# A change to a kernel

A Trainium2 kernel in raw Bass. Each change is traced through the code before it is run; then its result is given, and at the end why.

## The inputs

From the reference program:

~~~python
D_MODEL = 1024
BATCH = 1
SEQ = 128
DEPTH = 1
DEC_BATCH = 1
DEC_SEQ = 256
PAST_LEN = 128
GRID_W = 64
EPS = 1e-6
GLA_HEADS = 4
GLA_DK = 64
GLA_DV = 128
GLA_GATE_RANK = 16
GLA_GATE_NORM = 16.0
GLA_CHUNK = 32
GLA_KEY_W = GLA_HEADS * GLA_DK
GLA_VAL_W = GLA_HEADS * GLA_DV
MLA_HEADS = 4
Q_LORA = 256
KV_LORA = 128
NOPE_DIM = 64
ROPE_DIM = 32
V_DIM = 128
QK_DIM = NOPE_DIM + ROPE_DIM
MLA_OUT_W = MLA_HEADS * V_DIM
ROPE_THETA = 10000.0
ATTN_BLOCK = 128
MIX_W = GLA_VAL_W + MLA_OUT_W
IN_WIDTHS = (GLA_KEY_W, GLA_KEY_W, GLA_VAL_W, GLA_VAL_W, GLA_GATE_RANK, GLA_GATE_RANK, Q_LORA, KV_LORA, ROPE_DIM)
D_IN = sum(IN_WIDTHS)
N_EXPERTS = 64
TOP_K = 8
N_GROUPS = 8
TOPK_GROUPS = 4
D_EXPERT = 256
ROUTED_SCALE = 2.5
MOE_BLOCK = 128
kernel_name = 'hybrid_gla_mla_moe_diffusion_step'
~~~

The reference program's inputs, by name, type and shape:

~~~text
x_prompt: float32 [1, 128, 1024]
x_sample: float32 [1, 256, 1024]
c: float32 [1, 1024]
state_gla_fwd: float32 [1, 1, 4, 64, 128]
state_gla_bwd: float32 [1, 1, 4, 64, 128]
cache_mla_ckv: float32 [1, 1, 128, 128]
cache_mla_krope: float32 [1, 1, 128, 32]
c_ctx: float32 [1024]
w_ada: float32 [1, 1024, 6144]
b_ada: float32 [1, 6144]
g_norm1: float32 [1, 1024]
g_norm2: float32 [1, 1024]
w_in: float32 [1, 1024, 1984]
w_gk_fwd: float32 [1, 16, 256]
b_gk_fwd: float32 [1, 256]
w_gk_bwd: float32 [1, 16, 256]
b_gk_bwd: float32 [1, 256]
g_gla_out: float32 [1, 128]
g_q_lora: float32 [1, 256]
w_uq: float32 [1, 256, 384]
g_kv_lora: float32 [1, 128]
w_ukv: float32 [1, 128, 768]
g_qk_q: float32 [1, 96]
g_qk_k: float32 [1, 96]
w_out: float32 [1, 1024, 1024]
w_router: float32 [1, 1024, 64]
b_router: float32 [1, 64]
w_exp_gate: float32 [1, 64, 1024, 256]
w_exp_up: float32 [1, 64, 1024, 256]
w_exp_down: float32 [1, 64, 256, 1024]
w_sh_gate: float32 [1, 1024, 256]
w_sh_up: float32 [1, 1024, 256]
w_sh_down: float32 [1, 256, 1024]
~~~

## The kernel

This version passes the check below. Parts that the changes do not touch are left out, as marked.

~~~python
from contextlib import ExitStack
import numpy as np
import concourse.bass as bass
from concourse import mybir
F32 = mybir.dt.float32
F32R = mybir.dt.float32r
BF16 = mybir.dt.bfloat16
I32 = mybir.dt.int32
ALU = mybir.AluOpType
ACT = mybir.ActivationFunctionType
AX = mybir.AxisListType
P = 128
D = 1024
NC = D // P
NT = 3
TOK = NT * P
EPS = 1e-6
GH, GDK, GDV = 4, 64, 128
MH, NOPE, ROPE, VD = 4, 64, 32, 128
QK = NOPE + ROPE
QL, KL = 256, 128
NE, NG, TOPG, TOPK, DE = 64, 8, 4, 8, 256
SCALE_OUT = 2.5
GATE_NORM = 16.0
# ... lines 25 to 37 stand in the diff
    before = (i[:, None] <= i[None, :]).astype(np.float32)
    after = (i[:, None] >= i[None, :]).astype(np.float32)
    strict = (i[:, None] < i[None, :]).astype(np.float32)
    half = ROPE // 4
    freq = THETA ** (-np.arange(half, dtype=np.float32) / half)
    pos = np.arange(2 * P)
    ang = np.stack([(pos // GRID_W)[:, None] * freq, (pos % GRID_W)[:, None] * freq], 1)
    ang = ang.astype(np.float32)
# ... lines 46 to 73 stand in the diff
for _n, _w in (("g_gla_out", GDV), ("g_q_lora", QL), ("g_kv_lora", KL), ("g_qk_q", QK), ("g_qk_k", QK), ("b_router", NE)):
# ... lines 75 to 80 stand in the diff
def build(nc, A, O):
    ctx = ExitStack()
    with ctx:
        base = (nc.sbuf_base + 63) // 64 * 64
        def at(name, off, shape, dt=F32):
            return nc.alloc_sbuf_tensor_at(name, shape, dt, offset=base + int(off * KB))
        def sem(name):
            return ctx.enter_context(nc.semaphore(name))
# ... lines 89 to 102 left out
        key = at("key", 58.875, [P, 4, MH, QK])
# ... lines 104 to 138 left out
        ident, strict, ones = (keep[:, k * P:(k + 1) * P] for k in range(3))
        slotrow = keep[:, 3 * P:3 * P + PAIR]
        TCW, o = {}, 0
        for n, (_, w) in CW.items():
# ... lines 143 to 145 left out
        def tc(n):
            return tconst[:, TCW[n][0]:TCW[n][0] + TCW[n][1]]
# ... lines 148 to 150 left out
        def sm(*shape):
            n = int(np.prod(shape))
            a = small[:, small_used[0]:small_used[0] + n]
            small_used[0] += n
            if len(shape) == 2:
                a = a.rearrange("p (a b) -> p a b", b=shape[1])
            if len(shape) == 3:
                a = a.rearrange("p (a b c) -> p a b c", b=shape[1], c=shape[2])
            return a
# ... lines 160 to 183 left out
        ps = ctx.enter_context(nc.psum_tensor("ps", [P, 8, 512], F32))
# ... lines 185 to 190 left out
        S = {n: sem(n) for n in names}
# ... lines 192 to 196 left out
        xtmp = at("xtmp", 118, [P, D])
        w_router = at("w_router", 122, [P, NC, NE])
        x1 = at("x1", 46, [P, NT, D])
        sq3 = at("sq3", 10, [P, D])
        g2row = at("g2row", 58, [P, D])
        h2 = at("h2", 34, [P, NT, D])
        h2T = at("h2T", 62, [P, NC, TOK])
# ... lines 204 to 232 stand in the diff
        gt2_dram = nc.dram_tensor("gt2_spill", [2, D], F32, kind="Internal").ap()
        rt_used = [0]
        def rtile(*shape):
# ... lines 236 to 242 stand in the diff
                a = a.rearrange("p (a b c) -> p a b c", b=shape[1], c=shape[2])
            return a
        score, select, weight, picked = (rtile(NT, NE) for _ in range(4))
        top2 = rtile(NT * NG, 8)
        gscore, grank, gmask = rtile(NT, NG), rtile(NT, NG), rtile(NT, NG)
        gcmp, gcmp2 = rtile(NT, NG, NG), rtile(NT, NG, NG)
# ... lines 249 to 265 stand in the diff
        S.update({n: sem(n) for n in names2})
        gu_in = [sem(f"gu_in{k}") for k in range(2)]
# ... lines 268 to 270 left out
        misc = (["ckvT"] + [f"z{k}" for k in range(4)] + ["cqT0", "cqT1"]
                + [f"kv{t}{n}" for t in range(4) for n in range(2)] + [f"qm{t}" for t in range(NT)]
                + [f"keyT{h}" for h in range(MH)] + [f"qryT{h}" for h in range(MH)]
# ... lines 274 to 280 stand in the diff
                + [f"g{t}" for t in range(NT)] + ["s0"] + [f"s{t}{h}" for t in (1, 2) for h in range(MH)]
                + [f"b{v}{s}{n}" for v in range(3) for s in range(2) for n in range(2)] + ["q0", "q1"]
# ... lines 283 to 285 left out
        def mbank(n, w=512):
            return ps[:, 5 + misc_no[n] % 3, 0:w]
# ... lines 288 to 291 left out
        def _(sp):
# ... lines 293 to 299 left out
            for c in range(4):
                sp.dma_start(ada1[:, c, :], w_ada[:, c, 0:2 * D]).then_inc(ada1_in[c], 16)
# ... lines 302 to 305 left out
            for c in range(4, NC):
                sp.wait_ge(S["ada1_used"], c - 3)
                sp.dma_start(ada1[:, c - 4, :], w_ada[:, c, 0:2 * D]).then_inc(ada1_in[c - 4], 16)
# ... lines 309 to 321 left out
            for k in range(NADA):
# ... lines 323 to 325 left out
                sp.dma_start(ada2[k % 2][:], w_ada[:, 2 * g:2 * g + 2, (2 + v) * D:(3 + v) * D]).then_inc(ada2_in[k % 2], 16)
                if k == 1:
                    sp.wait_ge(S["misc_done"], misc_no["z0"])
# ... lines 329 to 336 left out
            sp.wait_ge(S["misc_sb"], misc_no["U1"] + 1)
            for d, name in ((0, "new_fwd"), (1, "new_bwd")):
                sp.dma_start(O[name][0, 0].rearrange("(b h) k v -> (h k) b v", h=2), state1[:, d]).then_inc(S["out_done"], 16)
            sp.wait_ge(S["misc_done"], misc_no["o2"] + 1)
# ... lines 341 to 344 left out
            sp.dma_start(w_router[:], rows_pc(A["w_router"][0], NE)).then_inc(S["w_router_in"], 16)
            sp.wait_ge(S["proj_sb"], proj_no["q1"] + 1)
            sp.dma_start(gt2_dram, gtrow[:]).then_inc(S["gt2_out"], 16)
            def load_gu(half, experts):
                for j, e in enumerate(experts):
                    sp.dma_start(raw_gu[half][j][:, 0], gate_of(e)).then_inc(gu_in[half], 16)
                    sp.dma_start(raw_gu[half][j][:, 1], up_of(e)).then_inc(gu_in[half], 16)
            def load_dn(half, experts):
                for j, e in enumerate(experts):
                    sp.dma_start(raw_dn[half][j][:], down_of(e)).then_inc(dn_in[half], 16)
            def gate_of(e):
                return A["w_exp_gate"][0, e].rearrange("(p c) n -> p c n", c=NC)
            def up_of(e):
                return A["w_exp_up"][0, e].rearrange("(p c) n -> p c n", c=NC)
# ... lines 359 to 366 stand in the diff
            sp.dma_start(w_shgu[:, 1], rows_pc(A["w_sh_up"][0], DE)).then_inc(S["shgu_in"], 16)
            sp.dma_start(w_shd[:], A["w_sh_down"][0].rearrange("(p c) n -> p c n", c=2)).then_inc(S["shd_in"], 16)
            sp.dma_start(late[:], A["c_late"]).then_inc(S["late_in"], 16)
            for t in range(NT):
                sp.wait_ge(S["x1_ready"], t + 1)
# ... lines 372 to 385 stand in the diff
                    experts = experts_of(u + 2)
                    sp.wait_ge(S["up_done"], u + 1)
# ... lines 388 to 390 left out
            sp.wait_ge(S["gather_done"], 4 * n_pairs + 4)
# ... lines 392 to 402 left out
        def _(pe):
            def mm(out, l, r, first, last):
                return nc.tensor.matmul(out, l, r, start=first, stop=last)
            def open_misc(n):
                k = misc_no[n]
                if k >= 3:
                    pe.wait_ge(S["misc_sb"], k - 2)
                return mbank(n)
# ... lines 411 to 658 left out
            def shared_up(t):
                pe.wait_ge(S["shgu_in"], 32)
                o = open_misc(f"sg{t}")
                for c in range(NC):
                    last = mm(o, h2T[:, c, t * P:(t + 1) * P], w_shgu[:, :, c, :], c == 0, c == NC - 1)
                last.then_inc(S["misc_done"], 1)
            def shared_down(t):
                pe.wait_ge(S["shd_in"], 16)
                pe.wait_ge(S["sh_a_ready"], t + 1)
# ... lines 668 to 670 left out
                last.then_inc(S["misc_done"], 1)
                pe.wait_ge(S["misc_sb"], misc_no[f"sa{t}"] + 1)
                for n in range(2):
# ... lines 674 to 676 left out
                    last.then_inc(S["misc_done"], 1)
# ... lines 678 to 688 left out
            shared_up(0)
# ... lines 690 to 728 stand in the diff
                    for t in range(NT):
                        for h in (h2h, h2l):
                            last = mm(ps[:, 4 + q, cc * PAIR:(cc + 1) * PAIR], h[:, t, 2 * q + cc, :], pick[:, t, :],
                                      t == 0 and h is h2h, t == NT - 1 and h is h2l)
                last.then_inc(S["gather_done"], 1)
            def gate_slots(first):
                for k in range(2):
                    for t in range(NT):
# ... lines 737 to 743 stand in the diff
                for c in range(NC):
                    if half == 0 and c % 4 == 0:
# ... lines 746 to 754 stand in the diff
                pe.wait_ge(S["gated"], u + 2)
                pe.wait_ge(S["ast_ready"], u + 1)
                if half == 0:
                    pe.wait_ge(S["slots_done"], p + 1)
# ... lines 759 to 776 stand in the diff
                pe.wait_ge(S["place_ready"], i + 1)
                pe.wait_ge(S["yl_done"], 2 * i + 2)
                for k in ks:
# ... lines 780 to 782 left out
                    for z in range(2):
# ... lines 784 to 790 stand in the diff
            pe.wait_ge(S["h2s_ready"], 1)
            pe.wait_ge(S["misc_sb"], len(misc))
            pe.sem_inc(S["turned"], 1)
            pe.sem_inc(S["y_done"], 2)
            pe.wait_ge(S["pick_ready"], 1)
            for q in range(4):
# ... lines 797 to 810 stand in the diff
                pe.wait_ge(S["pick_ready"], p + 2)
                for q in range(4):
                    pe.wait_ge(S["acc_done"], 12 * p + 9 + q)
# ... lines 814 to 820 stand in the diff
            chain = [0]
            def own(i):
                chain[0] += 1
                i.then_inc(S["act_chain"], 1)
                act.wait_ge(S["act_chain"], chain[0])
# ... lines 826 to 831 left out
            def take(n, out, w=512, rowsn=P, scale=None):
                act.wait_ge(S["proj_done"], proj_no[n] + 1)
                i = pbank(n, w)[0:rowsn]
                if scale is None:
                    nc.scalar.copy(out, i).then_inc(S["proj_sb"], 1)
                else:
                    nc.scalar.mul(out, i, scale).then_inc(S["proj_sb"], 1)
# ... lines 839 to 844 left out
            act.sem_inc(S["rn_ln"], 1)
            root(v1, t1, r1)
            for c in range(NC):
                act.wait_ge(S["xT_done"], c + 1)
                nc.scalar.copy(hT[:, c, :], ps[:, 4 + c % 4, 0:TOK]).then_inc(S["xT_sb"], 1)
# ... lines 850 to 856 left out
            act.sem_inc(S["rn_ln"], 1)
# ... lines 858 to 860 left out
            act.wait_ge(S["misc_sb"], misc_no["z3"] + 1)
# ... lines 862 to 916 left out
            def scores_take(t):
                act.wait_ge(S["proj_done"], proj_no[f"r{t}"] + 1)
                nc.scalar.activation(score[:, t, :], pbank(f"r{t}", NE), ACT.Sigmoid).then_inc(S["score_ready"], 1)
                act.wait_ge(S["score_ready"], t + 1)
                act.sem_inc(S["proj_sb"], 1)
# ... lines 922 to 924 left out
            act.wait_ge(S["misc_done"], misc_no["wo21"] + 1)
# ... lines 926 to 931 left out
            act.wait_ge(S["misc_done"], misc_no["wo21"] + 1)
            for t in range(NT):
                nc.scalar.copy(h2h[:, t], h2[:, t].rearrange("p (j c) -> p c j", c=NC)).then_inc(S["h2h_ready"], 1)
            for t in range(NT):
                if t:
                    act.wait_ge(S["sh_a_ready"], t)
                act.wait_ge(S["misc_done"], misc_no[f"sg{t}"] + 1)
                nc.scalar.activation(sh_sil[:], mbank(f"sg{t}")[:, 0:DE], ACT.Silu).then_inc(S["sh_sil_ready"], 1)
            def silu(p, half):
# ... lines 941 to 943 left out
                nc.scalar.activation(sil[:], ps[:, 0, 0:DE], ACT.Silu).then_inc(S["silu_done"], 1)
            def take_turned(p, half):
# ... lines 946 to 948 left out
                nc.scalar.copy(ast[:].rearrange("p f s -> p (f s)"), ps[:, 3, 0:2 * P]).then_inc(S["ast_ready"], 1)
            def high_y(p, half):
                u = 2 * p + half
                act.wait_ge(S["scat_done"], 6 * u + 6)
                for n in range(2):
                    act.wait_ge(S["y_done"], 2 * u + n + 3)
                    nc.scalar.copy(ys[:, 0, n * 512:(n + 1) * 512], ps[:, 1 + n, :]).then_inc(S["yh_done"], 1)
            def tokens(p, q):
                act.wait_ge(S["gather_done"], 4 * p + q + 1)
                nc.scalar.copy(xs[:, 2 * q:2 * q + 2, :].rearrange("p c s -> p (c s)"), ps[:, 4 + q, :]).then_inc(S["xs_act"], 1)
            act.wait_ge(S["shared_done"], 1)
            act.sem_inc(S["ast_ready"], 1)
# ... lines 961 to 967 stand in the diff
                high_y(p, 0)
# ... lines 969 to 975 left out
        def _(dve):
            V = nc.vector
            chain = [0]
            def own(i):
                chain[0] += 1
                i.then_inc(S["dve_chain"], 1)
                dve.wait_ge(S["dve_chain"], chain[0])
# ... lines 983 to 990 left out
            def take(n):
                dve.wait_ge(S["misc_done"], misc_no[n] + 1)
                return mbank(n)
            def freed(i):
                i.then_inc(S["misc_sb"], 1)
            ada_next = [0]
            def ada(n=1):
                for _ in range(n):
# ... lines 999 to 1001 left out
                    if k % 4 == 3:
# ... lines 1003 to 1005 left out
                        V.tensor_tensor(m, m, ps[0:98, 4, :], ALU.add).then_inc(S["ada2_sb"], 1)
                    ada_next[0] += 1
            V.memset(ps[:, 0, :], 0.0).then_inc(S["bank0_zero"], 1)
# ... lines 1009 to 1216 left out
            dve.wait_ge(S["misc_sb"], misc_no["o2"] + 1)
# ... lines 1218 to 1221 left out
            V.tensor_scalar(vo, sso, 1.0 / GDV, EPS, ALU.mult, ALU.add).then_inc(S["rn_in"], 1)
# ... lines 1223 to 1232 left out
            def residual(t):
                s = min(t, 1)
                for n in range(2):
# ... lines 1236 to 1238 left out
                    dve.wait_ge(S["misc_sb"], misc_no[f"wo{t}{n}"] + 1)
                    last = V.tensor_tensor(x1[:, t, h], x1[:, t, h], xtmp[:, h], ALU.add)
                last.then_inc(S["x1_ready"], 1)
            def norm2(t):
# ... lines 1243 to 1245 left out
                V.tensor_scalar(v3[:, t:t + 1], ss3[:, t:t + 1], 1.0 / D, EPS, ALU.mult, ALU.add).then_inc(S["rn_in"], 1)
                root(v3[:, t:t + 1], t3[:, t:t + 1], r)
                own(V.scalar_tensor_tensor(h2[:, t], x1[:, t], r, mul2[:, s], ALU.mult, ALU.mult))
                V.tensor_tensor(h2[:, t], h2[:, t], add2[:, s], ALU.add).then_inc(S["h2_ready"], 1)
# ... lines 1250 to 1259 left out
            residual(2)
            norm2(2)
# ... lines 1262 to 1267 stand in the diff
                last = V.max(top2[:, k, :], select[:, k // NG, k % NG * 8:k % NG * 8 + 8])
            own(last)
            gs = gscore.rearrange("p t g -> p (t g)")
            own(V.tensor_tensor(gs.unsqueeze(2), top2[:, :, 0:1], top2[:, :, 1:2], ALU.add))
            other = gscore.unsqueeze(2).to_broadcast([P, NT, NG, NG])
            self_ = gscore.unsqueeze(3).to_broadcast([P, NT, NG, NG])
# ... lines 1274 to 1291 left out
            V.tensor_copy(maskb, picked).then_inc(S["mask_ready"], 1)
            own(V.tensor_tensor(weight, score, picked, ALU.mult))
            own(V.tensor_reduce(wsum, weight, AX.X, ALU.add))
            own(V.reciprocal(wsum, wsum))
            own(V.scalar_tensor_tensor(weight, weight, SCALE_OUT, wsum.unsqueeze(2).to_broadcast([P, NT, NE]), ALU.mult, ALU.mult))
            def shared_act(t):
                dve.wait_ge(S["sh_sil_ready"], t + 1)
                i = take(f"sg{t}")
# ... lines 1300 to 1350 stand in the diff
                if t:
                    dve.wait_ge(S["misc_done"], misc_no[f"sd{t - 1}1"] + 1)
                freed(V.tensor_copy(sh_aT[:].rearrange("p f j -> p (f j)"), i[:, 0:2 * P]))
                for n in range(2):
                    i = take(f"sd{t}{n}")
                    freed(V.tensor_copy(acc[:, t, n * 512:(n + 1) * 512], i))
            dve.wait_ge(S["misc_sb"], len(misc))
            dve.sem_inc(S["shared_done"], 1)
            dve.wait_ge(S["x1_out"], 16 * NT)
# ... lines 1360 to 1374 stand in the diff
            def places(k):
                V.tensor_scalar(place[:, k, :], token, gtok[:, k:k + 1], None, ALU.is_equal).then_inc(S["place_ready"], 1)
            def tokens(p, q):
                dve.wait_ge(S["gather_done"], 4 * p + q + 1)
                V.tensor_copy(xs[:, 2 * q:2 * q + 2, :].rearrange("p c s -> p (c s)"), ps[:, 4 + q, :]).then_inc(S["xs_dve"], 1)
# ... lines 1380 to 1385 left out
            def low_y(p, half):
                u = 2 * p + half
                for n in range(2):
                    dve.wait_ge(S["yh_done"], 2 * u + n + 1)
                    h = slice(n * 512, (n + 1) * 512)
                    V.tensor_tensor(ys[:, 1, h], ps[:, 1 + n, :], ys[:].bitcast(F32)[:, 0, h], ALU.subtract).then_inc(S["yl_done"], 1)
            def add_scattered(p, half):
                i = 2 * p + half
                for k in range(6):
                    dve.wait_ge(S["scat_done"], 6 * i + k + 1)
                    a = acc[:, k // 2, k % 2 * 512:(k % 2 + 1) * 512]
                    V.tensor_tensor(a, a, ps[:, 4 + (6 * half + k) % 4, :], ALU.add).then_inc(S["acc_done"], 1)
            dve.sem_inc(S["gated"], 1)
            dve.sem_inc(S["yl_done"], 2)
            picks(0)
            tokens(0, 1)
            tokens(0, 3)
# ... lines 1403 to 1409 stand in the diff
                gated(p, 0)
# ... lines 1411 to 1422 left out
            dve.wait_ge(S["acc_done"], 12 * n_pairs + 6)
            dve.wait_ge(S["tail_in"], 48)
            for t in range(NT):
                own(V.tensor_tensor(acc[:, t], acc[:, t], gt2[:, min(t, 1)], ALU.mult))
                V.tensor_tensor(x1b[:, t], x1b[:, t], acc[:, t], ALU.add).then_inc(S["y_ready"], 1)
        @block.gpsimd
        def _(pool):
# ... lines 1430 to 1442 left out
            pool.sem_inc(S["krope_ready"], 1)
# ... lines 1444 to 1460 left out
            pool.sem_inc(S["h2s_ready"], 1)
# ... lines 1462 to 1466 left out
def kernel(**inputs):
# ... lines 1468 to 1479 left out
    gates = _np.zeros((32, 2, 2, P), _np.float32)
# ... lines 1481 to 1495 left out
~~~

## The check

Each version is built for the chip and then run in the instruction-level simulator with its race detector on. The run must end, and the outputs must be finite and agree with the reference within bounds. A version can fail by a data race, a semaphore race, a deadlock, NaN or inf, wrong values, a read of memory that it has not written, or a refusal by the build. The simulator fills memory that was never written with NaN and refuses most reads of bytes that still belong to an earlier tile.

## Change 1, to the kernel above

~~~diff
--- before.py
+++ after.py
@@ -25,13 +25,17 @@
 GRID_W = 64
 THETA = 10000.0
 SLOT = 64
-TPU = P // SLOT
+QTR = 32
+QPU = P // QTR
 PAIR = 2 * P
-NTILE = 112
-NUNIT = NTILE // TPU
-TILES = NTILE + 2 * TPU
+WIDE = 14
+NMAIN = NE // 2
+NOVER = 56
+NUNIT = NMAIN + NOVER // 2
 UNITS = NUNIT + 2
-GCOL = 2 * TPU + 2
+NJOB = NE + NOVER
+QMAIN, QOVER = NMAIN * QPU, 2 * NOVER
+GCOL = 2 * QPU + 2
 def shape_constants():
     i = np.arange(P)
     ident = np.eye(P, dtype=np.float32)
@@ -46,28 +50,35 @@
     cos, sin = np.cos(ang), np.sin(ang)
     c = np.stack([cos, cos], 2).reshape(2, P, ROPE).transpose(1, 0, 2).reshape(P, 2 * ROPE)
     s = np.stack([-sin, sin], 2).reshape(2, P, ROPE).transpose(1, 0, 2).reshape(P, 2 * ROPE)
-    slot = np.broadcast_to((np.arange(PAIR) % SLOT).astype(np.float32), (P, PAIR))
+    slot = np.broadcast_to((np.arange(PAIR) % QTR).astype(np.float32), (P, PAIR))
     earlier = np.broadcast_to((np.arange(NG)[None, :] < np.arange(NG)[:, None]).reshape(1, NG * NG), (P, NG * NG))
-    over = np.broadcast_to(np.arange(NTILE).astype(np.float32), (P, NTILE))
+    over = np.broadcast_to(np.arange(NOVER).astype(np.float32), (P, NOVER))
     percol = np.arange(P)[:, None]
+    minus = np.broadcast_to(-np.arange(NE).astype(np.float32), (P, NE))
+    unit, quarter = np.arange(NMAIN)[:, None], np.arange(QPU)[None, :]
+    first = quarter < np.where(unit < WIDE, 3, 2)
+    rankof = np.broadcast_to(np.where(first, unit, NE - 1 - unit).reshape(1, -1), (P, QMAIN))
+    within = np.where(first, quarter, np.where(unit < WIDE, 0, quarter - 2)).reshape(1, -1)
+    qoff = np.broadcast_to(QTR * np.concatenate([within, (np.arange(QOVER) % 2)[None]], 1), (P, QMAIN + QOVER))
+    step = np.broadcast_to(SLOT * np.arange(TOK // SLOT), (P, TOK // SLOT))
+    four = np.broadcast_to(4 * np.arange(NOVER // 4), (P, NOVER // 4))
     token = np.broadcast_to((np.arange(TOK) + 1).astype(np.float32), (P, TOK))
-    mine = (i[:, None] // SLOT == (np.arange(2 * TPU) % TPU)[None, :]).astype(np.float32)
+    mine = (i[:, None] // QTR == (np.arange(2 * QPU) % QPU)[None, :]).astype(np.float32)
     number = i[:, None] + 1 + P * np.arange(NT)[None, :]
-    sel = np.zeros((P, 2, P), np.float32)
-    sel[0, 0] = sel[1, 1] = 1.0
     return np.ascontiguousarray(np.concatenate(
-        [ident, before, after, strict, c, s, slot, earlier, over, percol, sel.reshape(P, 2 * P),
-         np.ones((P, P)), token, mine, number], 1).astype(np.float32))
+        [ident, before, after, strict, c, s, slot, earlier, np.ones((P, P)), token, mine, number,
+         over, percol, minus, rankof, qoff, step, four], 1).astype(np.float32))
 CW = {}
 _o = 0
 for _n, _w in (("ident", P), ("before", P), ("after", P), ("strict", P), ("cos", 2 * ROPE), ("sin", 2 * ROPE),
-               ("slot", PAIR), ("earlier", NG * NG), ("over", NTILE), ("percol", 1), ("sel", 2 * P), ("ones", P),
-               ("token", TOK), ("mine", 2 * TPU), ("number", NT)):
+               ("slot", PAIR), ("earlier", NG * NG), ("ones", P), ("token", TOK), ("mine", 2 * QPU), ("number", NT),
+               ("over", NOVER), ("percol", 1), ("minus", NE), ("rankof", QMAIN), ("qoff", QMAIN + QOVER),
+               ("step", TOK // SLOT), ("four", NOVER // 4)):
     CW[_n] = (_o, _w)
     _o += _w
 CONST_W = _o
 KEEP = ("ident", "strict", "ones", "slot")
-LATE = ("token", "mine", "number")
+LATE = ("token", "mine", "number", "over", "percol", "minus", "rankof", "qoff", "step", "four")
 KEEP_W, LATE_W = (sum(CW[_n][1] for _n in _k) for _k in (KEEP, LATE))
 RW = {}
 _o = 0
@@ -75,6 +86,7 @@
     RW[_n] = (_o, _w)
     _o += _w
 ROW_W = _o
+RT_W = 3072
 KB = 1024
 def rows_pc(w, n):
     return w.rearrange("(p c) n -> p c n", c=NC)
@@ -204,29 +216,33 @@
         h2h = at("h2h", 10, [P, NT, NC, P], F32R)
         h2l = at("h2l", 22, [P, NT, NC, P], F32R)
         w_shgu = at("w_shgu", 156, [P, 2, NC, DE])
-        w_shd = at("w_shd", 172, [P, 2, D])
-        sh_sil = at("sh_sil", 180, [P, DE])
+        w_shd = at("w_shd", 174, [P, 2, D])
+        sh_sil = at("sh_sil", 61, [P, DE])
         sh_a = [at(f"sh_a{t}", 58 + t, [P, DE]) for t in range(NT)]
-        sh_aT = at("sh_aT", 181, [P, 2, P])
+        sh_aT = at("sh_aT", 74, [P, 2, P])
         acc = at("acc", 34, [P, NT, D])
-        rt = at("rt", 189, [P, 3300])
-        rtb = at("rtb", 202.25, [P, 3 * NE + 2 * P], BF16)
-        posj = at("posj", 5.5, [P, NT, TILES])
-        jobs = at("jobs", 7.75, [1, NTILE + 1], I32)
+        rt = at("rt", 190, [P, RT_W])
+        rtb = at("rtb", 202, [P, 3 * NE + 2 * P + NE + 2], BF16)
+        posq = at("posq", 5.5, [P, NT, UNITS * QPU])
+        jobs = at("jobs", 9.5, [1, NJOB + 1], I32)
         gmov = at("gmov", 182, [P, NT, UNITS, GCOL], F32R)
-        late = at("late", 187.25, [P, LATE_W])
+        late = at("late", 203.25, [P, LATE_W])
         raw_gu = [[at(f"raw_gu{k}{j}", 78 + 32 * k + 16 * j, [P, 2, NC, DE]) for j in range(2)] for k in range(2)]
         raw_dn = [[at(f"raw_dn{k}{j}", 142 + 16 * k + 8 * j, [P, 2, D]) for j in range(2)] for k in range(2)]
         xs = at("xs", 46, [P, NC, PAIR])
         ys = at("ys", 54, [P, 2, D], F32R)
-        pick = at("pick", 189, [P, NT, PAIR], F32R)
-        place = at("place", 192, [P, 2, TOK], F32R)
-        act_a = at("act_a", 195, [P, DE])
-        ast = at("ast", 196, [P, 2, P])
-        sil = at("sil", 197, [P, DE])
-        token = late[:, 0:TOK]
-        mine = late[:, TOK:TOK + 2 * TPU]
-        number = late[:, TOK + 2 * TPU:]
+        pick = at("pick", 190, [P, NT, PAIR], F32R)
+        place = at("place", 193, [P, 2, TOK], F32R)
+        act_a = at("act_a", 196, [P, DE])
+        ast = at("ast", 197, [P, 2, P])
+        sil = at("sil", 198, [P, DE])
+        LCW, o = {}, 0
+        for n in LATE:
+            LCW[n] = (o, CW[n][1])
+            o += CW[n][1]
+        def lc(n):
+            return late[:, LCW[n][0]:LCW[n][0] + LCW[n][1]]
+        token, mine, number = lc("token"), lc("mine"), lc("number")
         x1b = at("x1b", 10, [P, NT, D])
         gt2 = at("gt2", 22, [P, 2, D])
         x1_dram = nc.dram_tensor("x1_spill", [P, NT, D], F32, kind="Internal").ap()
@@ -236,7 +252,7 @@
             n = int(np.prod(shape))
             a = rt[:, rt_used[0]:rt_used[0] + n]
             rt_used[0] += n
-            assert rt_used[0] <= 3300
+            assert rt_used[0] <= RT_W
             if len(shape) == 2:
                 a = a.rearrange("p (a b) -> p a b", b=shape[1])
             if len(shape) == 3:
@@ -249,17 +265,20 @@
         top8 = rtile(NT, 8)
         wsum = rtile(NT)
         posp = rtile(NT, NE)
-        cnt, ntile, base, end = (rtile(1) for _ in range(4))
-        thr, cmpc = rtile(TOK // SLOT), rtile(TOK // SLOT)
-        owner, owner2, offs = rtile(NTILE), rtile(NTILE), rtile(NTILE)
+        ncol = rtile(2)
+        rank, wide, narrow, cap, excess, ntile, base, end, pcount = (rtile(1) for _ in range(9))
+        kcmp, ownm = rtile(NE), rtile(QMAIN)
+        cmpc = rtile(TOK // SLOT)
+        owner, owner2, offs = rtile(NOVER), rtile(NOVER), rtile(NOVER)
         poT, gaT = rtile(NT, P), rtile(NT, P)
-        pthr, pcmp, pcount = rtile(NUNIT // 2), rtile(NUNIT // 2), rtile(1)
-        gslot, gtok, gtmp = sm(2), sm(2), sm(2, 2 * TPU)
+        pcmp = rtile(NOVER // 4)
+        gslot, gtok, gtmp = sm(2), sm(2), sm(2, 2 * QPU)
         maskb = rtb[:, 0:3 * NE].rearrange("p (t e) -> p t e", e=NE)
         strictb, onesb = rtb[:, 3 * NE:3 * NE + P], rtb[:, 3 * NE + P:3 * NE + 2 * P]
+        slotsb, countb = rtb[:, 3 * NE + 2 * P:4 * NE + 2 * P], rtb[:, 4 * NE + 2 * P:]
         ss3, v3, r3, t3 = sm(NT), sm(NT), sm(NT), sm(NT)
         names2 = ("x1_in w_router_in shgu_in shd_in g2_in late_in mod_rows gt2_out x1_out x1_ready sq_done h2_ready "
-                 "h2s_ready score_ready mask_ready cnt_sb owner_ready jobs_ready sh_sil_ready sh_a_ready "
+                 "h2s_ready score_ready mask_ready cnt_sb ownm_ready owner_ready jobs_ready tables_ready sh_sil_ready sh_a_ready "
                  "h2h_ready h2l_ready shared_done zeroed tail_in y_ready y_out "
                  "pick_ready gtmp_ready gather_done xs_act xs_dve gates_done slots_done place_ready up_done silu_done gated "
                  "turned ast_ready y_done yh_done yl_done scat_done acc_done").split()
@@ -274,7 +293,7 @@
                 + ["A00", "A01", "kendT0", "kendT1", "U0", "U1", "p0T", "o0"] + [f"p1T{h}" for h in range(MH)]
                 + ["A10", "A11", "pv0", "pv1", "o1"] + [f"p2T{h}" for h in range(MH)] + ["A20", "A21", "pv2", "o2"]
                 + ["mT00", "mT01", "wo00", "wo01", "mT10", "mT11", "wo10", "wo11", "mT20", "mT21", "wo20", "wo21"]
-                + ["sg0", "sg1", "pos", "cnt", "start", "sg2", "tabP", "tabG", "tabR", "tabJ", "tabK"]
+                + ["sg0", "sg1", "sg2", "pos", "key", "tabP", "tabG", "tabR", "tabJ", "tabK", "start", "overR", "overJ", "overK"]
                 + [f"{n}" for t in range(NT) for n in (f"sa{t}", f"sd{t}0", f"sd{t}1")])
         misc_no = {n: k for k, n in enumerate(misc)}
         proj = (["lr"] + [f"mla{t}" for t in range(NT)] + [f"qk{k}" for k in range(4)] + [f"v{t}" for t in range(NT)]
@@ -359,8 +378,8 @@
             def down_of(e):
                 return A["w_exp_down"][0, e].rearrange("(p c) n -> p c n", c=2)
             def experts_of(unit):
-                return [sp.value_load(jobs[0:1, bass.ds(unit * TPU + j, 1)] if not isinstance(unit, int)
-                                      else jobs[0:1, unit * TPU + j:unit * TPU + j + 1], min_val=0, max_val=NE - 1) for j in range(TPU)]
+                return [sp.value_load(jobs[0:1, bass.ds(unit * 2 + j, 1)] if not isinstance(unit, int)
+                                      else jobs[0:1, unit * 2 + j:unit * 2 + j + 1], min_val=0, max_val=NE - 1) for j in range(2)]
             sp.wait_ge(S["gt2_out"], 16)
             sp.wait_ge(S["proj_sb"], proj_no["b211"] + 1)
             sp.dma_start(w_shgu[:, 0], rows_pc(A["w_sh_gate"][0], DE)).then_inc(S["shgu_in"], 16)
@@ -372,14 +391,15 @@
                 sp.dma_start(x1_dram[:, t], x1[:, t]).then_inc(S["x1_out"], 16)
             sp.wait_ge(S["jobs_ready"], 1)
             sp.wait_ge(S["out_done"], 64)
+            sp.wait_ge(S["misc_done"], misc_no["sg2"] + 1)
             first = experts_of(0)
             load_gu(0, first)
             load_dn(0, first)
             second = experts_of(1)
             load_gu(1, second)
-            sp.wait_ge(S["shared_done"], 1)
             load_dn(1, second)
-            n_pairs = sp.value_load(jobs[0:1, NTILE:NTILE + 1], min_val=2, max_val=NUNIT // 2)
+            sp.wait_ge(S["tables_ready"], 1)
+            n_pairs = sp.value_load(jobs[0:1, NJOB:NJOB + 1], min_val=NMAIN // 2, max_val=NUNIT // 2)
             with sp.Fori(0, n_pairs - 1) as p:
                 for half in range(2):
                     u = 2 * p + half
@@ -690,39 +710,54 @@
             h2_t(2)
             router(2)
             shared_up(1)
+            shared_up(2)
             pe.wait_ge(S["mask_ready"], 1)
+            pe.wait_ge(S["late_in"], 16)
             o = open_misc("pos")
             for t in range(NT):
                 for b in range(t + 1):
                     last = mm(o[:, t * NE:(t + 1) * NE], strictb if b == t else onesb, maskb[:, b, :], b == 0, b == t)
             last.then_inc(S["misc_done"], 1)
-            o = open_misc("cnt")
-            for t in range(NT):
-                last = mm(o[0:NE, 0:1], maskb[:, t, :], onesb[:, 0:1], t == 0, t == NT - 1)
-            last.then_inc(S["misc_done"], 1)
-            pe.wait_ge(S["cnt_sb"], 1)
-            o = open_misc("start")
-            mm(o[0:NE, 0:1], strict[0:NE, 0:NE], ntile[0:NE], True, True).then_inc(S["misc_done"], 1)
-            shared_up(2)
+            o = open_misc("key")
+            for t in range(NT):
+                mm(o[0:NE, 0:NE], slotsb, maskb[:, t, :], t == 0, False)
+            mm(o[0:NE, 0:NE], ones[0:1, 0:NE], lc("minus")[0:1], False, True)
+            for t in range(NT):
+                mm(o[0:NE, NE:NE + 2], maskb[:, t, :], countb, t == 0, False)
+            mm(o[0:NE, NE:NE + 2], lc("minus")[0:1], ident[0:1, 0:2], False, True).then_inc(S["misc_done"], 1)
             for n, z in (("tabP", posp), ("tabG", weight)):
                 o = open_misc(n)
                 for t in range(NT):
                     last = nc.tensor.transpose(o[0:NE, t * P:(t + 1) * P], z[:, t, :], ident)
                 last.then_inc(S["misc_done"], 1)
+            pe.wait_ge(S["ownm_ready"], 1)
+            o = open_misc("tabR")
+            mm(o[0:1, 0:NE].rearrange("p (u j) -> p u j", j=2), lc("percol")[0:NE],
+               ownm[0:NE].rearrange("e (u q) -> e u q", q=QPU)[:, :, 0::QPU - 1], True, True).then_inc(S["misc_done"], 1)
+            pe.wait_ge(S["misc_sb"], misc_no["tabG"] + 1)
+            for n, z in (("tabJ", poT), ("tabK", gaT)):
+                o = open_misc(n)
+                for t in range(NT):
+                    last = mm(o[:, t * QMAIN:(t + 1) * QMAIN], z[0:NE, t, :], ownm[0:NE], True, True)
+                last.then_inc(S["misc_done"], 1)
+            pe.wait_ge(S["cnt_sb"], 1)
+            o = open_misc("start")
+            mm(o[0:NE, 0:1], strict[0:NE, 0:NE], ntile[0:NE], True, True).then_inc(S["misc_done"], 1)
             pe.wait_ge(S["owner_ready"], 1)
-            o = open_misc("tabR")
-            mm(o[0:1, 0:NTILE], tc("percol")[0:NE], owner[0:NE], True, True)
-            mm(o[0:1, NTILE:NTILE + 1], ntile[0:NE], ones[0:NE, 0:1], True, True).then_inc(S["misc_done"], 1)
-            pe.wait_ge(S["misc_sb"], misc_no["tabG"] + 1)
-            o = open_misc("tabJ")
-            for t in range(NT):
-                w = o[:, t * NTILE:(t + 1) * NTILE]
-                mm(w, poT[0:NE, t, :], owner[0:NE], True, False)
-                last = mm(w, ones[0:NE], offs[0:NE], False, True)
+            o = open_misc("overR")
+            mm(o[0:1, 0:NOVER], lc("percol")[0:NE], owner[0:NE], True, True)
+            mm(o[0:1, NOVER:NOVER + 1], ntile[0:NE], ones[0:NE, 0:1], True, True).then_inc(S["misc_done"], 1)
+            halves = owner[0:NE].unsqueeze(2).to_broadcast([NE, NOVER, 2])
+            o = open_misc("overJ")
+            for t in range(NT):
+                w = o[:, t * QOVER:(t + 1) * QOVER].rearrange("p (j h) -> p j h", h=2)
+                mm(w, poT[0:NE, t, :], halves, True, False)
+                last = mm(w, ones[0:NE], offs[0:NE].unsqueeze(2).to_broadcast([NE, NOVER, 2]), False, True)
             last.then_inc(S["misc_done"], 1)
-            o = open_misc("tabK")
-            for t in range(NT):
-                last = mm(o[:, t * NTILE:(t + 1) * NTILE], gaT[0:NE, t, :], owner[0:NE], True, True)
+            o = open_misc("overK")
+            for t in range(NT):
+                w = o[:, t * QOVER:(t + 1) * QOVER].rearrange("p (j h) -> p j h", h=2)
+                last = mm(w, gaT[0:NE, t, :], halves, True, True)
             last.then_inc(S["misc_done"], 1)
             def gather(p, q):
                 for cc in range(2):
@@ -737,7 +772,9 @@
                         g = gmov[:, t, first + k, :] if isinstance(first, int) else gmov[:, t, bass.ds(first + k, 1), :].rearrange("p a b -> p (a b)")
                         last = mm(ps[:, 3, PAIR + k * GCOL:PAIR + (k + 1) * GCOL], pick[:, t, k * P:(k + 1) * P], g, t == 0, t == NT - 1)
                 last.then_inc(S["gates_done"], 1)
-            def up(p, half):
+            def columns(wide):
+                return ((0, 64, 0), (64, 96, 0), (96, P, 1)) if wide else ((0, 64, 0), (64, P, 1))
+            def up(p, half, wide):
                 u = 2 * p + half
                 pe.wait_ge(gu_in[half], 64 * p + 64)
                 pe.wait_ge(S["gated"], u + 1)
@@ -746,9 +783,8 @@
                         pe.wait_ge(S["xs_act"], 2 * p + c // 4 + 1)
                     if half == 0 and c % 4 == 2:
                         pe.wait_ge(S["xs_dve"], 2 * p + c // 4 + 1)
-                    for j in range(TPU):
-                        last = mm(ps[j * SLOT:(j + 1) * SLOT, 0, :], xs[:, c, half * P + j * SLOT:half * P + (j + 1) * SLOT],
-                                  raw_gu[half][j][:, :, c, :], c == 0, c == NC - 1)
+                    for a, b, j in columns(wide):
+                        last = mm(ps[a:b, 0, :], xs[:, c, half * P + a:half * P + b], raw_gu[half][j][:, :, c, :], c == 0, c == NC - 1)
                 last.then_inc(S["up_done"], 1)
             def turn(p, half):
                 u = 2 * p + half
@@ -759,18 +795,15 @@
                 for f in range(2):
                     last = nc.tensor.transpose(ps[:, 3, f * P:(f + 1) * P], act_a[:, f::2], ident)
                 last.then_inc(S["turned"], 1)
-            def down(p, half):
+            def down(p, half, wide):
                 u = 2 * p + half
                 pe.wait_ge(S["ast_ready"], u + 2)
                 pe.wait_ge(dn_in[half], 32 * p + 32)
                 pe.wait_ge(S["yl_done"], 2 * u + 2)
                 for n in range(2):
                     for f in range(2):
-                        for j in range(TPU):
-                            r = slice(j * SLOT, (j + 1) * SLOT)
-                            last = mm(ps[r, 1 + n, :], ast[:, f, r],
-                                      raw_dn[half][j][:, f, n * 512:(n + 1) * 512],
-                                      f == 0, f == 1)
+                        for a, b, j in columns(wide):
+                            last = mm(ps[a:b, 1 + n, :], ast[:, f, a:b], raw_dn[half][j][:, f, n * 512:(n + 1) * 512], f == 0, f == 1)
                     last.then_inc(S["y_done"], 1)
             def scatter(p, half, ks):
                 i = 2 * p + half
@@ -784,7 +817,7 @@
                         last = mm(ps[:, 4 + (6 * half + k) % 4, :], place[:, 1 - half, t * P:(t + 1) * P],
                                   ys[:, z, n * 512:(n + 1) * 512], z == 0, z == 1)
                     last.then_inc(S["scat_done"], 1)
-            pe.wait_ge(S["misc_sb"], misc_no["tabK"] + 1)
+            pe.wait_ge(S["tables_ready"], 1)
             pe.wait_ge(S["proj_sb"], len(proj))
             for t in range(NT):
                 shared_down(t)
@@ -797,14 +830,14 @@
                 gather(0, q)
             gate_slots(0)
             pe.wait_ge(S["zeroed"], 2)
-            n_pairs = pe.value_load(jobs[0:1, NTILE:NTILE + 1], min_val=2, max_val=NUNIT // 2)
-            with pe.Fori(0, n_pairs) as p:
-                up(p, 0)
+            n_pairs = pe.value_load(jobs[0:1, NJOB:NJOB + 1], min_val=NMAIN // 2, max_val=NUNIT // 2)
+            def pair(p, wide):
+                up(p, 0, wide)
                 scatter(p, 0, range(3))
                 turn(p, 0)
                 scatter(p, 0, range(3, 6))
-                down(p, 0)
-                up(p, 1)
+                down(p, 0, wide)
+                up(p, 1, wide)
                 scatter(p, 1, range(3))
                 turn(p, 1)
                 scatter(p, 1, range(3, 6))
@@ -814,7 +847,11 @@
                     gather(p + 1, q)
                 pe.wait_ge(S["ast_ready"], 2 * p + 3)
                 gate_slots(2 * p + 2)
-                down(p, 1)
+                down(p, 1, wide)
+            with pe.Fori(0, WIDE // 2) as p:
+                pair(p, True)
+            with pe.Fori(WIDE // 2, n_pairs) as p:
+                pair(p, False)
             scatter(n_pairs, 0, range(6))
         @block.scalar
         def _(act):
@@ -961,7 +998,7 @@
             tokens(0, 0)
             tokens(0, 2)
             act.wait_ge(S["zeroed"], 2)
-            n_pairs = act.value_load(jobs[0:1, NTILE:NTILE + 1], min_val=2, max_val=NUNIT // 2)
+            n_pairs = act.value_load(jobs[0:1, NJOB:NJOB + 1], min_val=NMAIN // 2, max_val=NUNIT // 2)
             with act.Fori(0, n_pairs) as p:
                 silu(p, 0)
                 take_turned(p, 0)
@@ -1262,6 +1299,10 @@
             dve.wait_ge(S["gt2_out"], 16)
             V.tensor_copy(strictb, strict)
             V.tensor_copy(onesb, ones)
+            V.tensor_scalar(slotsb, ones[:, 0:NE], float(NE), None, ALU.mult)
+            V.memset(countb[:, 0:1], float(NE))
+            V.memset(countb[:, 1:2], 1.0)
+            dve.wait_ge(S["late_in"], 16)
             dve.wait_ge(S["score_ready"], NT)
             own(V.tensor_tensor(select, score, row("b_router").unsqueeze(1).to_broadcast([P, NT, NE]), ALU.add))
             for k in range(NT * NG):
@@ -1300,51 +1341,66 @@
                 freed(V.tensor_tensor(sh_a[t][:], i[:, DE:], sh_sil[:], ALU.mult))
                 dve.wait_ge(S["misc_sb"], misc_no[f"sg{t}"] + 1)
                 dve.sem_inc(S["sh_a_ready"], 1)
-            shared_act(0)
-            shared_act(1)
+            for t in range(NT):
+                shared_act(t)
             i = take("pos")
             freed(V.scalar_tensor_tensor(posp, i[:, 0:NT * NE].rearrange("p (t e) -> p t e", t=NT), 1.0, picked, ALU.add, ALU.mult))
-            i = take("cnt")
-            freed(V.tensor_copy(cnt[0:NE], i[0:NE, 0:1]))
-            ov = tc("over")[0:NE]
-            own(V.tensor_scalar(thr[0:NE], ov[:, 0:TOK // SLOT], float(SLOT), None, ALU.mult))
-            dve.wait_ge(S["misc_sb"], misc_no["cnt"] + 1)
-            own(V.tensor_scalar(cmpc[0:NE], thr[0:NE], cnt[0:NE], None, ALU.is_lt))
+            i = take("key")
+            own(V.tensor_copy(ncol[0:NE], i[0:NE, NE:NE + 2]))
+            freed(V.tensor_scalar(kcmp[0:NE], i[0:NE, 0:NE], ncol[0:NE, 0:1], None, ALU.is_gt))
+            dve.wait_ge(S["misc_sb"], misc_no["key"] + 1)
+            own(V.tensor_reduce(rank[0:NE], kcmp[0:NE], AX.X, ALU.add))
+            V.tensor_scalar(ownm[0:NE], lc("rankof")[0:NE], rank[0:NE], None, ALU.is_equal).then_inc(S["ownm_ready"], 1)
+            i = take("tabP")
+            freed(V.tensor_copy(poT[0:NE].rearrange("p t j -> p (t j)"), i[0:NE, 0:TOK]))
+            i = take("tabG")
+            freed(V.tensor_copy(gaT[0:NE].rearrange("p t j -> p (t j)"), i[0:NE, 0:TOK]))
+            i = take("tabR")
+            freed(V.tensor_copy(jobs[0:1, 0:NE], i[0:1, 0:NE]))
+            dve.wait_ge(S["misc_sb"], misc_no["tabR"] + 1)
+            dve.sem_inc(S["jobs_ready"], 1)
+            V.tensor_scalar(wide[0:NE], rank[0:NE], float(WIDE), float(QTR), ALU.is_lt, ALU.mult)
+            own(V.tensor_scalar(narrow[0:NE], rank[0:NE], float(NE - WIDE), float(QTR), ALU.is_ge, ALU.mult))
+            own(V.scalar_tensor_tensor(cap[0:NE], wide[0:NE], float(SLOT), narrow[0:NE], ALU.add, ALU.subtract))
+            own(V.tensor_tensor(excess[0:NE], ncol[0:NE, 1:2], cap[0:NE], ALU.subtract))
+            own(V.tensor_scalar(cmpc[0:NE], lc("step")[0:NE], excess[0:NE], None, ALU.is_lt))
             V.tensor_reduce(ntile[0:NE], cmpc[0:NE], AX.X, ALU.add).then_inc(S["cnt_sb"], 1)
             dve.wait_ge(S["cnt_sb"], 1)
+            i = take("tabJ")
+            off = lc("qoff").unsqueeze(1)
+            freed(V.scalar_tensor_tensor(posq[:, :, 0:QMAIN], i[:, 0:NT * QMAIN].rearrange("p (t j) -> p t j", t=NT), -1.0,
+                                         off[:, :, 0:QMAIN].to_broadcast([P, NT, QMAIN]), ALU.add, ALU.subtract))
+            def gates(i, a, b):
+                i = i[:, 0:NT * (b - a) * QPU].rearrange("p (t u j) -> p t u j", t=NT, j=QPU)
+                own(V.tensor_copy(gmov[:, :, a:b, 0:QPU], i))
+                freed(V.tensor_tensor(gmov[:, :, a:b, QPU:2 * QPU], i, gmov[:].bitcast(F32)[:, :, a:b, 0:QPU], ALU.subtract))
+            gates(take("tabK"), 0, NMAIN)
             i = take("start")
             freed(V.tensor_copy(base[0:NE], i[0:NE, 0:1]))
             dve.wait_ge(S["misc_sb"], misc_no["start"] + 1)
+            ov = lc("over")[0:NE]
             own(V.tensor_tensor(end[0:NE], base[0:NE], ntile[0:NE], ALU.add))
             own(V.tensor_scalar(owner[0:NE], ov, base[0:NE], None, ALU.is_ge))
             own(V.tensor_scalar(owner2[0:NE], ov, end[0:NE], None, ALU.is_lt))
             own(V.tensor_tensor(owner[0:NE], owner[0:NE], owner2[0:NE], ALU.mult))
             own(V.tensor_scalar(offs[0:NE], ov, base[0:NE], -float(SLOT), ALU.subtract, ALU.mult))
-            V.tensor_tensor(offs[0:NE], offs[0:NE], owner[0:NE], ALU.mult).then_inc(S["owner_ready"], 1)
-            shared_act(2)
-            i = take("tabP")
-            freed(V.tensor_copy(poT[0:NE].rearrange("p t j -> p (t j)"), i[0:NE, 0:TOK]))
-            i = take("tabG")
-            freed(V.tensor_copy(gaT[0:NE].rearrange("p t j -> p (t j)"), i[0:NE, 0:TOK]))
-            i = take("tabR")
-            own(V.tensor_copy(jobs[0:1, 0:NTILE], i[0:1, 0:NTILE]))
-            own(V.tensor_scalar(pthr[0:1], tc("over")[0:1, 0:NUNIT // 2], float(2 * TPU), None, ALU.mult))
-            freed(V.tensor_scalar(pcmp[0:1], pthr[0:1], i[0:1, NTILE:NTILE + 1], None, ALU.is_lt))
-            dve.wait_ge(S["misc_sb"], misc_no["tabR"] + 1)
+            V.scalar_tensor_tensor(offs[0:NE], offs[0:NE], cap[0:NE], owner[0:NE], ALU.subtract, ALU.mult).then_inc(S["owner_ready"], 1)
+            i = take("overR")
+            own(V.tensor_copy(jobs[0:1, NE:NJOB], i[0:1, 0:NOVER]))
+            freed(V.tensor_scalar(pcmp[0:1], lc("four")[0:1], i[0:1, NOVER:NOVER + 1], None, ALU.is_lt))
+            dve.wait_ge(S["misc_sb"], misc_no["overR"] + 1)
             own(V.tensor_reduce(pcount[0:1], pcmp[0:1], AX.X, ALU.add))
-            V.tensor_copy(jobs[0:1, NTILE:NTILE + 1], pcount[0:1])
-            i = take("tabJ")
-            V.memset(posj[:, :, NTILE:], -1.0)
-            freed(V.tensor_scalar(posj[:, :, 0:NTILE], i[:, 0:NT * NTILE].rearrange("p (t j) -> p t j", t=NT), -1.0, None, ALU.add))
-            i = take("tabK")[:, 0:NT * NTILE].rearrange("p (t u j) -> p t u j", t=NT, j=TPU)
-            dve.wait_ge(S["late_in"], 16)
+            own(V.tensor_scalar(jobs[0:1, NJOB:NJOB + 1], pcount[0:1], float(NMAIN // 2), None, ALU.add))
+            i = take("overJ")
+            V.memset(posq[:, :, QMAIN + QOVER:], -1.0)
+            freed(V.scalar_tensor_tensor(posq[:, :, QMAIN:QMAIN + QOVER], i[:, 0:NT * QOVER].rearrange("p (t j) -> p t j", t=NT), -1.0,
+                                         off[:, :, QMAIN:].to_broadcast([P, NT, QOVER]), ALU.add, ALU.subtract))
             V.memset(gmov[:, :, NUNIT:, :].bitcast(F32), 0.0)
-            V.memset(gmov[:, :, 0:NUNIT, 2 * TPU + 1:].bitcast(F32), 0.0)
-            V.tensor_copy(gmov[:, :, 0:NUNIT, 2 * TPU:2 * TPU + 1], number.unsqueeze(2).unsqueeze(3).to_broadcast([P, NT, NUNIT, 1]))
-            own(V.tensor_copy(gmov[:, :, 0:NUNIT, 0:TPU], i))
-            freed(V.tensor_tensor(gmov[:, :, 0:NUNIT, TPU:2 * TPU], i, gmov[:].bitcast(F32)[:, :, 0:NUNIT, 0:TPU], ALU.subtract))
-            dve.wait_ge(S["misc_sb"], misc_no["tabK"] + 1)
-            dve.sem_inc(S["jobs_ready"], 1)
+            V.memset(gmov[:, :, 0:NUNIT, 2 * QPU + 1:].bitcast(F32), 0.0)
+            V.tensor_copy(gmov[:, :, 0:NUNIT, 2 * QPU:2 * QPU + 1], number.unsqueeze(2).unsqueeze(3).to_broadcast([P, NT, NUNIT, 1]))
+            gates(take("overK"), NMAIN, NUNIT)
+            dve.wait_ge(S["misc_sb"], misc_no["overK"] + 1)
+            dve.sem_inc(S["tables_ready"], 1)
             dve.wait_ge(S["h2s_ready"], 1)
             for t in range(NT):
                 i = take(f"sa{t}")
@@ -1360,15 +1416,15 @@
             V.memset(place[:].bitcast(F32), 0.0).then_inc(S["zeroed"], 1)
             V.memset(ys[:].bitcast(F32), 0.0).then_inc(S["zeroed"], 1)
             def picks(p):
-                cols_ = posj[:, :, bass.ds(p * 2 * TPU, 2 * TPU)] if not isinstance(p, int) else posj[:, :, 0:2 * TPU]
-                V.tensor_tensor(pick[:].rearrange("p t (j s) -> p t j s", s=SLOT),
-                                slotrow.rearrange("p (j s) -> p j s", s=SLOT).unsqueeze(1).to_broadcast([P, NT, 2 * TPU, SLOT]),
-                                cols_.unsqueeze(3).to_broadcast([P, NT, 2 * TPU, SLOT]), ALU.is_equal).then_inc(S["pick_ready"], 1)
+                cols_ = posq[:, :, bass.ds(p * 2 * QPU, 2 * QPU)] if not isinstance(p, int) else posq[:, :, 0:2 * QPU]
+                V.tensor_tensor(pick[:].rearrange("p t (j s) -> p t j s", s=QTR),
+                                slotrow.rearrange("p (j s) -> p j s", s=QTR).unsqueeze(1).to_broadcast([P, NT, 2 * QPU, QTR]),
+                                cols_.unsqueeze(3).to_broadcast([P, NT, 2 * QPU, QTR]), ALU.is_equal).then_inc(S["pick_ready"], 1)
             def gate_slots(p):
                 dve.wait_ge(S["gates_done"], p + 1)
                 o = ps[:, 3, PAIR:PAIR + 2 * GCOL].rearrange("p (k g) -> p k g", k=2)
-                V.tensor_copy(gtok.unsqueeze(2), o[:, :, 2 * TPU:2 * TPU + 1])
-                V.tensor_tensor(gtmp, o[:, :, 0:2 * TPU], mine.unsqueeze(1).to_broadcast([P, 2, 2 * TPU]), ALU.mult).then_inc(S["gtmp_ready"], 1)
+                V.tensor_copy(gtok.unsqueeze(2), o[:, :, 2 * QPU:2 * QPU + 1])
+                V.tensor_tensor(gtmp, o[:, :, 0:2 * QPU], mine.unsqueeze(1).to_broadcast([P, 2, 2 * QPU]), ALU.mult).then_inc(S["gtmp_ready"], 1)
                 dve.wait_ge(S["gtmp_ready"], p + 1)
                 V.tensor_reduce(gslot, gtmp, AX.X, ALU.add).then_inc(S["slots_done"], 1)
                 dve.wait_ge(S["slots_done"], p + 1)
@@ -1403,7 +1459,7 @@
             gate_slots(0)
             dve.sem_inc(S["place_ready"], 1)
             places(0)
-            n_pairs = dve.value_load(jobs[0:1, NTILE:NTILE + 1], min_val=2, max_val=NUNIT // 2)
+            n_pairs = dve.value_load(jobs[0:1, NJOB:NJOB + 1], min_val=NMAIN // 2, max_val=NUNIT // 2)
             with dve.Fori(0, n_pairs) as p:
                 dve.wait_ge(S["gates_done"], p + 1)
                 picks(p + 1)
~~~

### Trace

1. The diff, in order.
- Constants: 32-slot quarters (QTR 32, QPU 4), NMAIN 32, NOVER 56, NUNIT 60, UNITS 62, NJOB 120, QMAIN 128, QOVER 112, GCOL 10. New tables minus, rankof, qoff, step and four; LATE grows.
- SBUF map: w_shd 174, sh_sil 61, sh_aT 74, rt 190, rtb 202, posq 5.5, jobs 9.5, late 203.25, pick to sil up by 1 KiB.
- rtile list: rank, ownm, cap, excess and others. rtb gains slotsb and countb. New semaphores `ownm_ready` and `tables_ready`.
- misc list: sg0, sg1, sg2, pos, key, tabP, tabG, tabR, tabJ, tabK, start, overR, overJ, overK.
- SP: new wait on sg2, the `shared_done` wait before `load_dn(1, second)` removed, `n_pairs` after `tables_ready`.
- PE: table matmuls reordered and the early `cnt_sb` wait moved. up/down use `columns(wide)`, with two Fori loops.
- ACT: bound of `n_pairs`. DVE: rank and owner computation, the two table phases, picks and gate_slots by quarter.

2. Space. gmov holds 3·62·10·4 = 7440 B from 182 KiB, ending at 189.27, below rt. rt is 12 KiB, 190 to 202. rtb is (192+256+64+2)·2 = 1028 B, ending at 203.004. late is 384+8+3+56+1+64+128+240+6+14 = 904 floats = 3616 B, from 203.25 to 206.78. The Trainium skill's SBUF size table leaves about 208 KiB, that is 212992 B; late ends at 208128+3616 = 211744 B plus `base`. The value of `nc.sbuf_base` is not printed, so the fit stays open. No overlap among the ones counted here.

3. rt use: 768+192+72+384+24+3+192 = 1635 through posp. Then 2+9+64+128+6+168+768+14 gives 2794, under 3072. The assertion holds.

4. Does the moved w_shd let `load_dn(1, second)` run early? raw_dn[1] spans 158 to 174 and w_shgu 156 to 172. SP waits `misc_done` for sg2, so all three shared_up groups have read w_shgu. w_shd starts at 174. Closed by `sp.wait_ge(S["misc_done"], misc_no["sg2"] + 1)`. sh_sil at 61 to 62 sits after sh_a2 and before h2T; sh_aT at 74 starts where h2T ends.

5. Key matmuls. slotsb.T @ maskb gives 64·cnt(n) in each row, and the minus row adds -n. The second group gives 64·cnt(m)-m and cnt(m). Its start flag clears bits over the bank's two quadrants, but columns 0:64 are already complete, so nothing is lost. Ranks are distinct, since n < 64. slotsb and countb are written by VectorE before own() steps that complete, and mask_ready follows; PE waits for it. Closed.

6. Units. For u < 14, quarters 0 to 2 serve rank u and quarter 3 serves rank 63-u, matching `(0, 64, 0), (64, 96, 0), (96, P, 1)`. For u = 20 the split is 2 and 2, matching the narrow form. The output starts 0, 64 and 96 are legal column tiles, and the groups lie in different quadrants, so their flags do not clear each other. Capacities are 96, 64 and 32: cap = 64 + 32·wide - 32·narrow. Consistent.

7. misc order. With sg0 at index s: sg1 s+1, sg2 s+2, pos s+3, key s+4, tabP s+5, tabG s+6, tabR s+7, tabJ s+8, tabK s+9, start s+10, overR s+11, overJ s+12, overK s+13. PE opens in that order and VectorE takes in that order. No cycle shows: tabR needs ownm_ready, which needs only key; start needs cnt_sb, which needs tabR freed, and tabR precedes it on PE.

8. Inputs of tabP. PE runs `for n, z in (("tabP", posp), ("tabG", weight))` and transposes `z[:, t, :]`. posp is written by VectorE: `freed(V.scalar_tensor_tensor(posp, i[:, 0:NT * NE]...` after `take("pos")`; that write raises misc_sb from s+3 to s+4. Which PE wait needs s+4 before tabP? open_misc waits `misc_sb >= k - 2`. For pos, k = s+3, so s+1. For key, k = s+4, so s+2. For tabP, k = s+5, so s+3, which says only that indices up to sg2 (s+2) are freed. The write of posp is the next increment.

9. Other waits before tabP on PE: `mask_ready` 1 and `late_in` 16 before pos, and nothing in the key block. The old code had `pe.wait_ge(S["cnt_sb"], 1)` between pos and tabP, and cnt_sb was raised by VectorE after posp and several own() steps. That wait now stands below tabK. Could PE's own work order it? VectorE waits for pos's misc_done, but PE does not wait in return; it goes on to key's matmuls and then the transposes. When sg2 is already freed, nothing holds PE while VectorE computes posp. The engines are unsynchronised except by semaphores, as the Trainium skill's architecture page says. Transposes of t = 0 can therefore read old bytes of rt.

10. weight, the tabG operand: it is written through own() before shared_act(0), so misc_sb at s+1 or more covers it. tabG opens at s+4, which covers posp, but only after tabP has read it.

11. Later reads: ownm by ownm_ready; poT and gaT by `misc_sb >= tabG + 1`; ntile by cnt_sb; owner and offs by owner_ready. In the second phase overR reads ntile, covered. posq and gmov are read after tables_ready. These close.

12. Weighing. The unordered pair of step 9 exists on every schedule: the posp write on VectorE and the tabP read on TensorE have no semaphore path. Stale numbers in poT would be a consequence, but the race detector names the pair first. The SBUF top and the size of `small` rest on unprinted lines and carry less weight. The forecast is a data race on posp.

Verdict before the run: it fails with a data race (chance of passing: 4 in 100).

### Result

The version failed with a data race.

~~~text
RaceCondition: Single-core race (core 0)
WRITE(rt_123) without proper synchronization with prior op READ(rt_123) which is PE instruction #633, but this WRITE is only synchronized with PE instructions through #624.
Prior Instruction I-1292 :  PE Matmult wait:S[misc_sb]>=66 out=[dt.float32@ps_set+3584:[[4096, 64], [1, 128]]] in=[dt.float32@keep_49_set:[[640, 128], [1, 128]], dt.float32@rt_123_set+1443:[[3072, 128], [1, 64]]] start_tensor_calc=True stop_tensor_calc=True is_transpose=True tile_size=(128, 64) tile_position=(0, 0) 
Current Instruction I-2909 : DVE TensorScalarPtr wait:S[misc_done]>=67 out=[dt.float32@rt_123_set+1443:[[3072, 128], [1, 192]]] in=[dt.float32@ps_set+2560:[[4096, 128], [1, 192]], 1, dt.float32@rt_123_set+576:[[3072, 128], [1, 192]]] op0=AluOpType.add reverse0=False op1=AluOpType.mult reverse1=False apply_transpose=False is_tensor_scalar_addr=False is_scalar_tensor_tensor=True is_tensor_tensor_scan=False negate_second_output=False  update:S[misc_sb]++1
~~~

## Trying a fix

Step 9 found this. PE #633 is the first tabP transpose, reading `posp` at rt offset 1443 under its own `misc_sb>=66`; the VectorE write there waits `misc_done>=67`, so pos has index 66. The transpose needs `misc_sb>=67`, which the moved `cnt_sb` wait used to imply.

~~~diff
--- before.py
+++ after.py
@@ -726,4 +726,5 @@
                 mm(o[0:NE, NE:NE + 2], maskb[:, t, :], countb, t == 0, False)
             mm(o[0:NE, NE:NE + 2], lc("minus")[0:1], ident[0:1, 0:2], False, True).then_inc(S["misc_done"], 1)
+            pe.wait_ge(S["misc_sb"], misc_no["pos"] + 1)
             for n, z in (("tabP", posp), ("tabG", weight)):
                 o = open_misc(n)
~~~

The wait for 67 is met only by the completed write of `posp`, so all tabP transposes follow it; `weight` is older in VectorE order. VectorE needs nothing later on TensorE than pos's matmuls for that write, and these precede the wait, so no deadlock arises. No bytes or counts move. The later table reads have their own waits. What remains is a fault hidden behind this one, in left-out tenants of the moved SBUF ranges or in the two loops. Chance of passing: 80 in 100.

The patched version passed the check.

The run confirms that waiting for the `posp` write ends the race and shows no second fault in the simulator; the patched version was not run on a chip. The patch cures the fault and gives up only the overlap of the `tabP` transposes with that write, which their data never allowed. Taking `tabG` before `tabP` everywhere would also give `tabP` the needed bank wait, but the wait before `tabJ` would then have to name `tabP` in place of `tabG`, since `tabJ` reads `poT`; that was not run.

## Why change 1 failed

The Trainium skill's architecture page gives the rule: engines run in parallel, and only semaphores order them. Before the change more than one thing protected the read: among them, the `cnt_sb` wait came after the `posp` write, and `tabP` stood four places after `pos`, so its own `open_misc` wait covered that write too. A chip is exposed too: a transpose that runs early puts whatever bytes `rt` held before into `poT`, and so into the slot tables. How often it would is not run.

The trace in hindsight. The forecast of a data race on `posp` was right, and steps 8 and 9 decided it. Recounted: `posp` starts at float 1443 of `rt` and ends at 1635, the list ends at 2794, and `late` ends at 211744 B plus `base`. The result settles the space doubt of step 2, since the build accepted the layout and the patched version passed. That pass also supports the closings of steps 4, 5, 7 and 11 in the simulator. Step 2 left `nc.sbuf_base` open, and step 12 the size of `small`, because both rest on unprinted lines.

To carry over. When a change reorders stages that share rotating banks with a k - 2 wait, or moves a wait, recount for each later read of an SBUF table which increment marks its write and whether the reader still waits for that value.
